# A change to a kernel

A Trainium2 kernel in raw Bass. Each change is traced through the code before it is run; then its result is given, and at the end why.

## The inputs

From the reference program:

~~~python
D_MODEL = 1024
BATCH = 1
SEQ = 512
DEPTH = 1
CHUNK = 64
Q_BLOCK = 128
SB_HEADS = 8
SB_HD = 64
SB_DIM = SB_HEADS * SB_HD
ML_HEADS = 4
ML_HD = 128
ML_DIM = ML_HEADS * ML_HD
CONV_W = 4
MEM_LEN = 256
MEM_HEADS = 4
MEM_HD = 128
MEM_DIM = MEM_HEADS * MEM_HD
N_BRANCH = 3
N_KEYS = 128
N_EXPERTS = N_KEYS * N_KEYS
PEER_HEADS = 8
PEER_QDIM = 256
PEER_HALF = PEER_QDIM // 2
PEER_TOPK = 16
PEER_BLOCK = 128
EPS = 1e-6
IN_COLS = 3 * SB_DIM + 3 * ML_DIM + 2 * ML_HEADS + ML_DIM + MEM_DIM + N_BRANCH * D_MODEL
kernel_name = "hybrid_stickbreak_mlstm_memxattn_peer"
_drawn_inputs = setup_inputs
def setup_inputs(seed: int = 0) -> dict:
    key = jax.random.key(seed)
    ks = jax.random.split(key, 26)
    def nrm(k, shape, scale):
        return jax.random.normal(k, shape, jnp.float32) * scale
    L = DEPTH
    return {
        "x": nrm(ks[0], (BATCH, SEQ, D_MODEL), 1.0),
        "mem": nrm(ks[1], (BATCH, MEM_LEN, D_MODEL), 1.0),
        "g_mix": 1.0 + nrm(ks[2], (L, D_MODEL), 0.1),
        "w_in": nrm(ks[3], (L, D_MODEL, IN_COLS), D_MODEL ** -0.5),
        "b_igate": nrm(ks[4], (L, ML_HEADS), 0.1),
        "b_fgate": 3.0 + nrm(ks[5], (L, ML_HEADS), 0.5),
        "conv_w": nrm(ks[6], (L, CONV_W, 2 * ML_DIM), 0.5),
        "conv_b": nrm(ks[7], (L, 2 * ML_DIM), 0.02),
        "ml_norm_g": 1.0 + nrm(ks[8], (L, ML_HD), 0.1),
        "mem_norm_g": 1.0 + nrm(ks[9], (L, D_MODEL), 0.1),
        "w_mem_kv": nrm(ks[10], (L, D_MODEL, 2 * MEM_DIM), D_MODEL ** -0.5),
        "q_norm_g": 1.0 + nrm(ks[11], (L, MEM_HD), 0.1),
        "k_norm_g": 1.0 + nrm(ks[12], (L, MEM_HD), 0.1),
        "w_sb_o": nrm(ks[13], (L, SB_DIM, D_MODEL), SB_DIM ** -0.5),
        "w_ml_o": nrm(ks[14], (L, ML_DIM, D_MODEL), ML_DIM ** -0.5),
        "w_mem_o": nrm(ks[15], (L, MEM_DIM, D_MODEL), MEM_DIM ** -0.5),
        "b_gate": nrm(ks[16], (L, N_BRANCH * D_MODEL), 0.1),
        "w_out": nrm(ks[17], (L, D_MODEL, D_MODEL), D_MODEL ** -0.5),
        "g_ffn": 1.0 + nrm(ks[18], (L, D_MODEL), 0.1),
        "w_peer_q": nrm(ks[19], (L, D_MODEL, PEER_HEADS * PEER_QDIM), D_MODEL ** -0.5),
        "peer_k1": nrm(ks[20], (L, PEER_HEADS, N_KEYS, PEER_HALF), PEER_HALF ** -0.5),
        "peer_k2": nrm(ks[21], (L, PEER_HEADS, N_KEYS, PEER_HALF), PEER_HALF ** -0.5),
        "peer_u": nrm(ks[22], (L, N_EXPERTS, D_MODEL), D_MODEL ** -0.5),
        "peer_v": nrm(ks[23], (L, N_EXPERTS, D_MODEL), 0.5),
    }
def setup_inputs(seed=0):
    import zlib
    import numpy as np
    out = dict(_drawn_inputs(seed))
    spreads = {}
    factors = {'b_igate': 64.0, 'conv_b': 3.348, 'q_norm_g': 3.16, 'k_norm_g': 3.259}
    for name, (base, spread) in spreads.items():
        noise = np.random.default_rng([zlib.crc32(name.encode()), seed]).standard_normal(out[name].shape)
        drawn = base * np.exp(spread * noise) if base else spread * noise
        out[name] = __import__('jax').numpy.asarray(drawn.astype(out[name].dtype))
    for name, factor in factors.items():
        out[name] = (out[name] * factor).astype(out[name].dtype)
    return out
~~~

## The kernel

This version passes the check below. Parts that the changes do not touch are left out, as marked.

~~~python
from contextlib import ExitStack
import concourse.bass as bass
import numpy as np
from concourse import mybir
F32 = mybir.dt.float32
F32R = mybir.dt.float32r
BF16 = mybir.dt.bfloat16
U32 = mybir.dt.uint32
ALU = mybir.AluOpType
ACT = mybir.ActivationFunctionType
AX = mybir.AxisListType
P = 128
T = 512
TT = T // P
D = 1024
KD = D // P
MEM = 256
MT = MEM // P
SBH, SBD = 8, 64
MLH = 4
NH = 4
HD = 128
BANK = 512
CAUSAL_AT = [0, 512, 1024, 896]
CAUSAL = 1280
EPS = 1e-6
HD_SCALE = HD ** -0.5
# ... lines 28 to 37 left out
RING, N_PRE = 0, NKEYS
N_TOP, PER_BLOCK = 52, 12
N_GATE = N_TOP + PER_BLOCK * (NBLK // 4)
PAIRS = SBH // 2
MASKED = -1.0e30
SPREAD = 128.0
KEEP = 1.0 - 1.0 / SPREAD
# ... lines 45 to 51 stand in the diff
        return
    eng.wait_ge(sem, value)
def build(nc, A, out, gates_dram, pre_dram, acts_dram):
    ctx = ExitStack()
    with ctx:
        def sb(name, cols, dt=F32, rows=P):
            return ctx.enter_context(nc.sbuf_tensor(name, [rows, cols], dt))
        def sem(name):
            return ctx.enter_context(nc.semaphore(name))
# ... lines 61 to 65 left out
        cols = sb("cols", NCOLS)
# ... lines 67 to 71 left out
        key_cols = sb("key_cols", 32)
# ... lines 73 to 75 left out
        def carve(name, at, size, dt=F32):
            assert at + size <= STORE, (name, at + size)
            with ExitStack() as held:
                if at:
                    held.enter_context(nc.sbuf_tensor("before_" + name, [P, at], F32))
                place[name] = held.enter_context(nc.sbuf_tensor(name, [P, size], dt))
            return place[name][:, :]
# ... lines 83 to 91 left out
        ml_v = carve("ml_v", 32768, TT * MLH * (HD + 1))
        ml_o = carve("ml_o", 34832, 2048)
        mem_q = carve("mem_q", 36880, 2048)
        y_sbT = carve("y_sbT", 38928, 2048)
# ... lines 96 to 104 stand in the diff
        ident_bf = carve("ident_bf", 51088, P, BF16)
        mask_bf = carve("mask_bf", 51152, P, BF16)
# ... lines 107 to 113 left out
        pre_stage = carve("pre_stage", 5120, 1024)
        y_ml = carve("y_ml", 22528, 2048)
        squares = carve("squares", 24576, 2048)
        mergedT = carve("mergedT", 22528, 4096)
        x_again = carve("x_again", 26624, 4096)
        y_r = carve_r("y_r", 30720, 12288)
# ... lines 120 to 152 left out
        xr4 = parts(xT_r, KD, T)
        mr4 = parts(memT_r, KD, MEM)
# ... lines 155 to 159 left out
        raw3 = w_raw.rearrange("p (s c) -> p s c", c=D)
        wr4 = w_r.rearrange("p (s w c) -> p s w c", s=2, w=2)
        projT3 = projT.rearrange("p (g t) -> p g t", t=T)
        mergedT3 = mergedT.rearrange("p (g t) -> p g t", t=T)
# ... lines 164 to 166 left out
        ml_v4 = ml_v.rearrange("p (t h c) -> p t h c", t=TT, c=HD + 1)
# ... lines 168 to 173 left out
        y_ml4 = y_ml.rearrange("p (t h c) -> p t h c", t=TT, c=HD)
        y_ml3 = y_ml.rearrange("p (t c) -> p t c", c=512)
        yT = [y.rearrange("p (g t) -> p g t", t=T) for y in (y_sbT, y_mlT, y_memT)]
        gate_s3 = gate_s.rearrange("p (s c) -> p s c", c=2 * T)
        conv_out = work[:, 0:1024].rearrange("p (s t) -> p s t", t=T)
# ... lines 179 to 190 stand in the diff
        top_v = top_lists[:, 0:1024].rearrange("p (t c) -> p t c", t=TT)
# ... lines 192 to 219 left out
        ps = ctx.enter_context(nc.psum_tensor("ps", [P, 8 * BANK], F32))
# ... lines 221 to 227 stand in the diff
        squared, rooted, scaled = sem("squared"), sem("rooted"), sem("scaled")
# ... lines 229 to 231 left out
        w_in = [sem(f"w_in{s}") for s in range(4)]
        w_hi_ready, w_lo_ready, item_done = sem("w_hi_ready"), sem("w_lo_ready"), sem("item_done")
        proj_out, n_out, pq_out, h_out, out_tile = sem("proj_out"), sem("n_out"), sem("pq_out"), sem("h_out"), sem("out_tile")
# ... lines 235 to 241 stand in the diff
        qk_squared, qk_rooted, qk_normed = sem("qk_squared"), sem("qk_rooted"), sem("qk_normed")
# ... lines 243 to 250 stand in the diff
        qkT_done, qkT_out = sem("qkT_done"), sem("qkT_out")
        ms_ready, mmax_ready, mexp_ready, mp_ready, mpT_done, mpT_out, my_done, my_out = (
            sem("ms_ready"), sem("mmax_ready"), sem("mexp_ready"), sem("mp_ready"), sem("mpT_done"),
            sem("mpT_out"), sem("my_done"), sem("my_out"))
# ... lines 255 to 279 left out
        def _(pool):
# ... lines 281 to 287 left out
            pool.affine_select(out=ident[:, :], in_=ident[:, :], compare_op=ALU.not_equal, fill=1.0, base=0,
                               pattern=[[-1, P]], channel_multiplier=1).then_inc(const_made, 1)
            pool.affine_select(out=neg_tri[:, :], in_=neg_tri[:, :], compare_op=ALU.is_ge, fill=0.0, base=0,
                               pattern=[[-1, P]], channel_multiplier=1).then_inc(const_made, 1)
            pool.affine_select(out=mask, in_=mask, compare_op=ALU.is_gt, fill=MASKED, base=0,
                               pattern=[[1, P]], channel_multiplier=-1).then_inc(const_made, 1)
            pool.iota(iota_top[:, :], pattern=[[1, TOPK]], base=0, channel_multiplier=0,
                      allow_small_or_imprecise_dtypes=True).then_inc(const_made, 1)
            def keep_causal(buf, done):
                for kt in range(TT):
                    block_ = buf[:, CAUSAL_AT[kt]:CAUSAL_AT[kt] + P]
                    ins = pool.affine_select(out=block_, in_=block_, compare_op=ALU.is_ge,
                                             fill=0.0, base=0, pattern=[[1, P]], channel_multiplier=-1)
                ins.then_inc(done, 1)
            def low_ws(base, count):
                def four(o, m):
                    for q in range(m):
                        n = base + q
                        pool.wait_ge(w_hi_ready, o * 4 + (n + 1))
                        pool.tensor_tensor(wr4[:, n % 2, 1, :], raw3[:, n % 4, :], wr4[:, n % 2, 0, :].bitcast(F32),
                                           ALU.subtract).then_inc(w_lo_ready, 1)
                if count >= 4:
                    with pool.Fori(0, count // 4) as o:
# ... lines 311 to 330 stand in the diff
                pool.wait_ge(u_hi, n + 1)
                pool.tensor_tensor(u2[n % 4][:, 1, :], u_raw[n % 4], u2[n % 4][:, 0, :].bitcast(F32),
                                   ALU.subtract).then_inc(u_lo, 1)
        @block.sync
        def _(sp):
            for i in range(TT):
# ... lines 337 to 356 stand in the diff
            sp.wait_ge(my_done, NH)
# ... lines 358 to 364 stand in the diff
            sp.dma_start(xa3, A["x"].rearrange("(t p) d -> p t d", p=P)).then_inc(xa_in, 16)
            for p in range(4, 12):
                load_item(I_BR + p, (I_BR + p) % 4)
                load_pre(p)
            def load_items(first, last):
                with sp.Fori((first - I_OUT) // 4, (last - I_OUT) // 4) as i:
# ... lines 371 to 373 left out
            sp.wait_ge(h_out, 2 * TT)
            sp.dma_start(keysT3, A["keysT"]).then_inc(keys_in, 16)
            load_items(I_PQ + 4, ITEMS)
            def load_u(n, s):
                if not isinstance(n, int) or n >= 4:
                    wait_low_u(sp, n - 4)
                sp.dma_start(u_raw[s], A["u"][n]).then_inc(u_in[s], 16)
            def load_v(n, s):
                at_least(sp, v_lo, n - 3)
                sp.dma_start(vr[:, s, :], A["v"][n]).then_inc(v_in[s], 16)
# ... lines 384 to 449 left out
        def _(pe):
            def turn(dst, src, rows_=P):
                return pe.transpose(dst, src, ident[0:rows_, 0:rows_])
            def take_item(n):
                pe.wait_ge(w_lo_ready, n + 1)
            def t_item(n, s, b, act, landed=None):
                take_item(n)
                for k in range(KD):
                    if landed is not None:
                        pe.wait_ge(landed, k + 1)
                    for ww, wa in PARTS:
                        ins = pe.matmul(bank(b), wr4[:, s, ww, k * P:(k + 1) * P], act[:, wa, k, :],
                                        start=k == 0 and ww + wa == 0, stop=k == KD - 1 and ww == 1)
                ins.then_inc(item_done, 1)
            def n_item(n, s, j, b0, act, tiles, landed=None):
                take_item(n)
                for k in range(2):
                    if landed is not None:
                        pe.wait_ge(landed, (2 * j + k) // 2 + 1)
                    for t in range(tiles):
                        for ww, wa in PARTS:
                            ins = pe.matmul(bank(b0 + t), act[:, wa, 2 * j + k, t * P:(t + 1) * P],
                                            wr4[:, s, ww, k * BANK:(k + 1) * BANK],
                                            start=j == 0 and k == 0 and ww + wa == 0,
                                            stop=j == 3 and k == 1 and ww == 1, skip_group_check=True)
                ins.then_inc(item_done, 1)
# ... lines 476 to 498 left out
            for b in range(4):
                if b == 0:
                    pe.wait_ge(memT_out, KD)
                elif b == 1:
                    pe.wait_ge(proj_out, I_IF)
                    pe.wait_ge(rows_made, 1)
                elif b >= 2:
                    pe.wait_ge(n_out, (b - 1) * TT)
                for j in range(4):
# ... lines 508 to 518 stand in the diff
                pe.wait_ge(y_out, PAIRS - 1)
                for i, r in enumerate((r_a, r_m)):
                    for t in range(TT):
                        at = (i * TT + t) * 4
                        ins = turn(bank(6)[:, at:at + 4], r[:, t * P:(t + 1) * P], 4)
                ins.then_inc(cols_turned, 1)
            def causal(s, kt, q0=None):
                q0 = kt if q0 is None else q0
                at = s * 3 * BANK + CAUSAL_AT[kt] + (q0 - kt) * P
                return ps[:, at:at + T - q0 * P]
            def part(buf, kt, q0=None, q1=TT):
                q0 = kt if q0 is None else q0
                return buf[:, CAUSAL_AT[kt] + (q0 - kt) * P:CAUSAL_AT[kt] + (q1 - kt) * P]
# ... lines 532 to 544 left out
            def sb_suffix(h):
# ... lines 546 to 552 left out
                ins.then_inc(suffix_done, 1)
            def sb_values(p):
                pe.wait_ge(a_ready, 2 * p + 2)
                at_least(pe, y_out, p)
                for kt in range(TT):
                    for h in range(2):
# ... lines 559 to 611 stand in the diff
            for h in range(NH):
                for t in range(TT):
                    ins = turn(bank(h)[:, t * P:(t + 1) * P], mem_q3[:, t, h * HD:(h + 1) * HD])
                ins.then_inc(qkT_done, 1)
            for h in range(NH):
                for t in range(MT):
# ... lines 618 to 624 stand in the diff
                for t in range(TT):
                    at = (h % 2) * 2 * BANK + t * MEM
                    ins = pe.matmul(ps[:, at:at + MEM], mem_qT3[:, h, t * P:(t + 1) * P], mem_kT3[:, h, :],
                                    start=True, stop=True)
# ... lines 629 to 635 stand in the diff
                for m in range(MT):
                    for t in range(TT):
                        ins = turn(bank(4 + m)[:, t * P:(t + 1) * P],
                                   probs[h % 2][:, t * MEM + m * P:t * MEM + (m + 1) * P])
# ... lines 640 to 664 stand in the diff
                        for k in range(4):
                            for ww, wa in PARTS:
                                at = (wa * 4 + k) * T
                                act = y_r[:, at:at + T] if isinstance(b, int) else y_r[:, bass.ds(b * 8 * T + at, T)]
                                ins = pe.matmul(bank(b0 + e), wr4[:, n % 2, ww, (e * 4 + k) * P:(e * 4 + k + 1) * P],
                                                act, start=k == 0 and ww + wa == 0, stop=k == 3 and ww == 1)
                    ins.then_inc(item_done, 1)
# ... lines 672 to 679 stand in the diff
                        n_item(n, n % 2, j, 4 * b, gr4, TT, landed=m_lo if b == 0 else None)
            take_item(I_PQ - 1)
            for t in range(TT):
# ... lines 683 to 687 left out
                ins.then_inc(item_done if t == TT - 1 else out_tile, 1)
# ... lines 689 to 794 left out
        def _(act):
# ... lines 796 to 821 left out
            def mem_norm():
# ... lines 823 to 825 left out
                act.activation(roots[:, TT:S_Q], sums[:, TT:S_Q], ACT.Sqrt, bias=eps_col[:, :],
                               scale=1.0 / D).then_inc(rooted, 1)
            def high_w(n, q):
                act.wait_ge(w_in[q], (n // 4 + 1) * 16 if isinstance(n, int) else n * 4 + (16 - 4 * q))
                at_least(act, item_done, n - 1)
                act.activation(wr4[:, q % 2, 0, :], raw3[:, q, :], ACT.Copy).then_inc(w_hi_ready, 1)
# ... lines 832 to 834 left out
            for k in range(KD):
                act.wait_ge(turned, k + 1)
                act.activation(xr4[:, 0, k, :], bank(k), ACT.Copy,
                               scale=cols[:, C_MIX + k:C_MIX + k + 1]).then_inc(xT_hi, 1)
            for n in range(4):
                act.wait_ge(item_done, n + 1)
                act.activation(projT3[:, n, :], bank(n), ACT.Copy, scale=SBD ** -0.5).then_inc(proj_out, 1)
# ... lines 842 to 844 left out
            with act.Fori(1, I_IF // 4) as i:
                for s in range(4):
                    act.wait_ge(item_done, i * 4 + (s + 1))
# ... lines 848 to 851 left out
            act.wait_ge(item_done, I_N)
# ... lines 853 to 855 left out
            for b in range(4):
                for j in range(4):
                    n = I_N + 4 * b + j + 2
                    high_w(n, n % 4)
                    if j >= 2:
# ... lines 861 to 871 stand in the diff
                act.wait_ge(z_ready, p + 1)
                for h in range(2):
                    step(act.activation(lk[h], region(h), ACT.Abs))
                for h in range(2):
                    act.wait_ge(act_step, steps[0] - 1)
                    step(act.activation(lk[h], lk[h], ACT.Exp, scale=-1.0))
                if p == 0:
                    act.wait_ge(rows_made, 1)
                    act.activation(r_m, r_m, ACT.Exp, scale=-1.0).then_inc(thr_made, 1)
                for h in range(2):
                    act.wait_ge(act_step, steps[0] - 1 + h)
                    act.activation(lk[h], lk[h], ACT.Ln, bias=1.0).then_inc(ln_ready, 1)
            def hi_part(h):
                act.wait_ge(keep_ready, h + 1)
                act.activation(lkr[0][h % 2], lk[h % 2], ACT.Copy).then_inc(keep_hi, 1)
            def exp_part(h):
                act.wait_ge(suffix_done, h + 1)
                at_least(act, y_done, h // 2)
                act.activation(aw[h % 2], region(h % 2), ACT.Exp).then_inc(a_ready, 1)
            def high_ws(*ns):
                for n in ns:
# ... lines 893 to 917 stand in the diff
                act.activation(mem_qT3[:, h, :], bank(h), ACT.Copy, scale=qg_scaled[:, 0:1]).then_inc(qkT_out, 1)
            act.wait_ge(qkT_done, NH + 1)
# ... lines 920 to 926 stand in the diff
                for t in range(TT):
                    at = (h % 2) * 2 * BANK + t * MEM
                    d = 8 + (h % 2) * 4 + t
                    ins = act.activation(probs[h % 2][:, t * MEM:(t + 1) * MEM], ps[:, at:at + MEM], ACT.Exp,
                                         bias=den[:, (h % 2) * 4 + t:(h % 2) * 4 + t + 1], accum_out=den[:, d:d + 1])
# ... lines 932 to 938 stand in the diff
                act.activation(probsT[:, h % 2, :, :], bank(4, 2).rearrange("p (m t) -> p m t", t=T),
# ... lines 940 to 945 stand in the diff
            act.wait_ge(mlT_out, MLH)
            act.activation(y_r[:, 4096:6144], y_mlT, ACT.Copy).then_inc(y_hi, 1)
            act.wait_ge(my_out, NH)
            act.wait_ge(y_lo, 2)
            act.activation(y_r[:, 8192:10240], y_memT, ACT.Copy).then_inc(y_hi, 1)
            def gate_of(b, i):
                act.wait_ge(pre_back[i], b * 16 + 16)
# ... lines 953 to 959 stand in the diff
                    gate_of(b, i)
# ... lines 961 to 968 left out
            for t in range(TT):
# ... lines 970 to 972 left out
                act.activation(roots[:, c_], sums[:, c_], ACT.Sqrt, bias=eps_col[:, :],
                               scale=1.0 / D).then_inc(h_rooted, 1)
            for k in range(KD):
                act.wait_ge(hT_done, k + 1)
                g_ = cols[:, C_FFN + k:C_FFN + k + 1]
                act.activation(hr4[:, 0, k, :], bank(k), ACT.Copy, scale=g_).then_inc(hT_hi, 1)
# ... lines 979 to 1056 left out
        def _(dve):
# ... lines 1058 to 1111 left out
            dve.tensor_tensor(r_m, r_b, r_max, ALU.add).then_inc(rows_made, 1)
            natural = [sb_v3, None, ml_o3, mem_q3]
            for b in range(4):
                conv(2 * b)
                conv(2 * b + 1)
                dve.wait_ge(item_done, I_N + 4 * b + 4)
                for t in range(TT):
                    src = bank(4 * (1 - b % 2) + t)
                    if b == 1:
                        ins = dve.tensor_copy(ml_v4[:, t, :, 0:HD], src.rearrange("p (h c) -> p h c", c=HD))
                    else:
                        ins = dve.tensor_copy(natural[b][:, t, :], src)
                    ins.then_inc(n_out, 1)
            dve.wait_ge(n_out, 4 * TT)
# ... lines 1126 to 1141 stand in the diff
            link(dve.reciprocal(rstd[:, S_Q:S_ML], roots[:, S_Q:S_ML]))
            def spread(col, n, m):
                return col.unsqueeze(2).broadcast_to([P, n, m])
            q_ = mem_q.rearrange("p (g c) -> p g c", c=HD)
# ... lines 1146 to 1151 stand in the diff
                dve.wait_ge(ln_ready, h + 1)
                dve.scalar_tensor_tensor(out=lk[h % 2], in0=region(h % 2), scalar=0.0, in1=lk[h % 2],
                                         op0=ALU.max, op1=ALU.add).then_inc(keep_ready, 1)
            def low_part(h):
                dve.wait_ge(keep_hi, h + 1)
                dve.tensor_tensor(lkr[1][h % 2], lk[h % 2], lkr[0][h % 2].bitcast(F32), ALU.subtract).then_inc(keep_lo, 1)
# ... lines 1158 to 1195 stand in the diff
                base = h % 2 * 3 * BANK
                d_ = ps[:, base:base + 2 * BANK].rearrange("p (a b) -> p a b", b=BANK)[:, :, HD:2 * HD + 2:HD + 1]
                m_ = key_cols[:, 16 + h:32:4].rearrange("p (a b) -> p a b", b=2)
                o_ = den[:, 0:4].rearrange("p (a b) -> p a b", b=2)
                link(dve.scalar_tensor_tensor(out=o_, in0=d_, scalar=-1.0, in1=m_, op0=ALU.mult, op1=ALU.max))
                link(dve.tensor_tensor(o_, o_, d_, ALU.max))
                link(dve.reciprocal(den[:, 4:8], den[:, 0:4]))
                for t in range(TT):
# ... lines 1204 to 1233 stand in the diff
                dve.tensor_reduce(den[:, n4:n4 + 4], ps[:, (h % 2) * 2 * BANK:(h % 2 + 1) * 2 * BANK].rearrange(
                    "p (t m) -> p t m", m=MEM), AX.X, ALU.max, negate=True).then_inc(mmax_ready, 1)
            def mem_share(h):
                n4 = (h % 2) * 4
                dve.wait_ge(mexp_ready, h + 1)
                link(dve.reciprocal(den[:, 16 + n4:20 + n4], den[:, 8 + n4:12 + n4]))
                p_ = probs[h % 2].rearrange("p (t m) -> p t m", m=MEM)
# ... lines 1241 to 1252 stand in the diff
                    mem_share(h + 2)
            for b in (1, 2):
# ... lines 1255 to 1268 stand in the diff
                    dve.wait_ge(br_used, b * 8 + (g + 1))
                    dve.tensor_tensor(m_, m_, g_, ALU.add).then_inc(gated, 1)
            def merged_lo(q):
# ... lines 1272 to 1278 stand in the diff
                gate_branch(2, i)
# ... lines 1280 to 1283 left out
            def add_x(b, t):
                c_ = slice(b * BANK, (b + 1) * BANK)
                dve.tensor_tensor(h3[:, t, c_], bank(4 * b + t), xa3[:, t, c_], ALU.add).then_inc(h_out, 1)
            def norm_h(t):
# ... lines 1288 to 1290 left out
                dve.tensor_scalar(hs3[:, t, :], h3[:, t, :], rstd[:, c_], None, ALU.mult).then_inc(h_normed, 1)
            dve.wait_ge(item_done, I_OUT + 4)
# ... lines 1293 to 1303 left out
            for k in range(KD):
                g_ = cols[:, C_FFN + k:C_FFN + k + 1]
# ... lines 1306 to 1313 left out
            def top16(vals, idx, width, src, src2):
                n = len(vals)
                def at(x, g):
# ... lines 1317 to 1501 left out
    acts_dram = nc.dram_tensor("acts_out", (N_PRE - RING, P, T), F32, kind="Internal").ap()
# ... lines 1503 to 1505 left out
~~~

## The check

Each version is built for the chip and then run in the instruction-level simulator with its race detector on. The run must end, and the outputs must be finite and agree with the reference within bounds. A version can fail by a data race, a semaphore race, a deadlock, NaN or inf, wrong values, a read of memory that it has not written, or a refusal by the build. The simulator fills memory that was never written with NaN and refuses most reads of bytes that still belong to an earlier tile.

## Change 1, to the kernel above

~~~diff
--- before.py
+++ after.py
@@ -45,7 +45,15 @@
 I_T, I_IF, I_N, I_KV, I_G, I_BR, I_OUT, I_PQ = 0, 16, 18, 34, 42, 66, 78, 86
 ITEMS = 102
 PARTS = ((0, 0), (0, 1), (1, 0))
-EXP_AFTER, TURN_AFTER = (10, 20, 31, 42), (20, 31, 42, 49)
+KV_AT = (34, 35, 37, 38, 40, 41, 43, 44)
+GATES_IN_KV = 4
+def gate_at(m):
+    return I_KV + 2 + 3 * m if m < GATES_IN_KV else I_G + m
+def weights_of(n):
+    if n in KV_AT:
+        return I_KV + KV_AT.index(n)
+    return I_G + (n - I_KV - 2) // 3 if I_KV <= n < I_G + GATES_IN_KV else n
+EXP_AFTER, TURN_AFTER = (10, 20, 31, 42), (20, 32, 43, 49)
 C_MIX, C_MEM, C_FFN, C_BGATE, C_CONVW, C_CONVB, C_MLG, C_QG, C_KG, NCOLS = 0, 8, 16, 24, 48, 80, 88, 89, 90, 91
 def at_least(eng, sem, value):
     if isinstance(value, int) and value <= 0:
@@ -96,9 +104,9 @@
         y_mlT = carve("y_mlT", 40976, 2048)
         y_memT = carve("y_memT", 43024, 2048)
         rows = carve("rows", 40976, 4096)
+        r_all = carve("r_all", 40976, 2048)
         work = carve("work", 45072, 5120)
         memT_r = carve_r("memT_r", 46096, 4096)
-        sel = carve("sel", 50192, 512)[0:4, :]
         tri_r = carve_r("tri_r", 50704, P)
         ones_r = carve_r("ones_r", 50832, P)
         mask = carve("mask", 50960, P)
@@ -179,12 +187,13 @@
         lk = [work[:, 0:CAUSAL], work[:, CAUSAL:2 * CAUSAL]]
         lkr = [(x[:, 0:CAUSAL], x[:, CAUSAL:2 * CAUSAL]) for x in (lk_hi, lk_lo)]
         aw = [work[:, 2 * CAUSAL:3 * CAUSAL], work[:, 3 * CAUSAL:4 * CAUSAL]]
+        ew = lk + aw
         probs = [work[:, 0:1024], work[:, 1024:2048]]
         probsT = work[:, 2048:4096].rearrange("p (s m t) -> p s m t", s=2, t=T)
         def row(n):
             return rows[0:4, n * T:(n + 1) * T]
         r_abs, r_f, r_lf, r_b, r_a, r_max, r_m, r_zero = (row(n) for n in range(8))
-        sel3 = sel.rearrange("p (h c) -> p h c", c=P)
+        r_all3 = r_all.rearrange("p (h t) -> p h t", t=T)
         S_X, S_Q, S_K, S_ML, S_H = 0, 6, 22, 30, 46
         sc3 = scores.rearrange("p (s c) -> p s c", c=TT * NKEYS)
         pick = [picks[:, n * 2048:(n + 1) * 2048] for n in range(2)]
@@ -221,7 +230,7 @@
         def bank(b, n=1):
             return ps[:, b * BANK:(b + n) * BANK]
         const_set, const_made = sem("const_set"), sem("const_made")
-        sel_made = sem("sel_made")
+        max_out, max_in = sem("max_out"), sem("max_in")
         params_in, keys_in, xa_in = sem("params_in"), sem("keys_in"), sem("xa_in")
         x_in = [sem(f"x_in{i}") for i in range(TT)]
         mem_in = sem("mem_in")
@@ -235,7 +244,7 @@
         pre_out, sig_done, br_used, gated = sem("pre_out"), sem("sig_done"), sem("br_used"), sem("gated")
         pre_stored = [sem(f"pre_stored{s}") for s in range(2)]
         pre_back = [sem(f"pre_back{s}") for s in range(4)]
-        y_hi, y_lo, m_zero, m_hi, m_lo = sem("y_hi"), sem("y_lo"), sem("m_zero"), sem("m_hi"), sem("m_lo")
+        y_hi, y_lo, m_hi, m_lo = sem("y_hi"), sem("y_lo"), sem("m_hi"), sem("m_lo")
         if_ln = sem("if_ln")
         rows_made, thr_made, cols_turned, cols_out = sem("rows_made"), sem("thr_made"), sem("cols_turned"), sem("cols_out")
         q_scaled, conv_done, silu_done, sig_o = sem("q_scaled"), sem("conv_done"), sem("silu_done"), sem("sig_o")
@@ -243,8 +252,8 @@
         z_ready, ln_ready, keep_ready = sem("z_ready"), sem("ln_ready"), sem("keep_ready")
         sb_consts, keep_hi, keep_lo = sem("sb_consts"), sem("keep_hi"), sem("keep_lo")
         suffix_done, a_ready, y_done, y_out = sem("suffix_done"), sem("a_ready"), sem("y_done"), sem("y_out")
-        s_ready, d_ready, e_ready, w_ready, w_masked, num_done, num_out = (
-            sem("s_ready"), sem("d_ready"), sem("e_ready"), sem("w_ready"), sem("w_masked"), sem("num_done"),
+        s_ready, d_ready, e_ready, e_masked, w_ready, num_done, num_out = (
+            sem("s_ready"), sem("d_ready"), sem("e_ready"), sem("e_masked"), sem("w_ready"), sem("num_done"),
             sem("num_out"))
         ml_squared, ml_rooted, ml_normed, mlT_done, mlT_out = (
             sem("ml_squared"), sem("ml_rooted"), sem("ml_normed"), sem("mlT_done"), sem("mlT_out"))
@@ -311,20 +320,11 @@
                         four(o, 4)
                 if count % 4:
                     four(count // 4, count % 4)
-            pool.memset(sel, 0.0).then_inc(sel_made, 1)
-            pool.wait_ge(sel_made, 1)
-            pool.affine_select(out=sel3, in_=sel3, compare_op=ALU.not_equal, fill=1.0, base=0,
-                               pattern=[[-1, 4], [0, P]], channel_multiplier=1).then_inc(sel_made, 1)
-            low_ws(0, I_G + 19)
+            low_ws(0, I_G + 18)
             for h in range(MLH):
-                pool.wait_ge(w_ready, h + 1)
-                keep_causal(lk[h % 2], w_masked)
-                if h >= 1:
-                    low_ws(I_G + 18 + h, 1)
-            low_ws(I_G + 22, 4)
-            pool.wait_ge(mlT_done, MLH)
-            pool.memset(mergedT, 0.0).then_inc(m_zero, 1)
-            low_ws(I_BR + 2, ITEMS - I_BR - 2)
+                pool.wait_ge(e_ready, h + 1)
+                keep_causal(ew[h], e_masked)
+            low_ws(I_G + 18, ITEMS - I_G - 18)
             pool.iota(iota3, pattern=[[1, NKEYS], [0, PAIR]], base=0, channel_multiplier=0,
                       allow_small_or_imprecise_dtypes=True).then_inc(const_made, 1)
             for n in range(N_TOP):
@@ -337,20 +337,28 @@
                 sp.dma_start(xs3[:, i, :], A["x"][i * P:(i + 1) * P, :]).then_inc(x_in[i], 16)
             def load_item(n, s):
                 at_least(sp, w_lo_ready, n - 3)
-                sp.dma_start(raw3[:, s, :], A["w"][n]).then_inc(w_in[s], 16)
+                w = weights_of(n) if isinstance(n, int) else n
+                sp.dma_start(raw3[:, s, :], A["w"][w]).then_inc(w_in[s], 16)
             load_item(0, 0)
             sp.dma_start(cols[:, :], A["cols"]).then_inc(params_in, 16)
             sp.dma_start(bif[:, :], A["bif"]).then_inc(params_in, 16)
             for s in range(1, 4):
                 load_item(s, s)
             sp.dma_start(mems3, A["mem"].rearrange("(t p) d -> p t d", p=P)).then_inc(mem_in, 16)
-            with sp.Fori(1, (I_G + 2) // 4) as i:
+            with sp.Fori(1, (I_KV + 2) // 4) as i:
                 for s in range(4):
                     load_item(i * 4 + s, s)
-            load_item(I_G + 2, 0)
-            load_item(I_G + 3, 1)
+            sp.wait_ge(rows_made, 1)
+            sp.dma_start(acts_dram[0, 0:4, :], r_max).then_inc(max_out, 16)
+            loaded = I_KV + 2
             for m in range(24):
-                load_item(I_G + m + 4, (I_G + m) % 4)
+                while loaded <= gate_at(m) + 4:
+                    load_item(loaded, loaded % 4)
+                    loaded += 1
+                if m == 1:
+                    sp.wait_ge(max_out, 16)
+                    sp.dma_start(r_all, acts_dram[0, 0:4, :].rearrange("h t -> (h t)").partition_broadcast(P)
+                                 ).then_inc(max_in, 16)
                 sp.wait_ge(pre_out, m + 1)
                 sp.dma_start(pre_dram[m // 2, :, (m % 2) * T:(m % 2 + 1) * T],
                              pre_stage[:, (m % 2) * T:(m % 2 + 1) * T]).then_inc(pre_stored[m % 2], 16)
@@ -358,7 +366,7 @@
             for s in range(2):
                 sp.wait_ge(pre_stored[s], 12 * 16)
             def load_pre(p):
-                at_least(sp, gated, 2 * p - 6)
+                at_least(sp, br_used if p < 8 else gated, 2 * p - (6 if p < 8 else 14))
                 sp.dma_start(gate_s3[:, p % 4, :], pre_dram[p]).then_inc(pre_back[p % 4], 16)
             for p in range(4):
                 load_pre(p)
@@ -508,11 +516,19 @@
                     n = I_N + 4 * b + j
                     n_item(n, n % 2, j, 4 * (1 - b % 2), xr4, TT)
             pe.wait_ge(n_out, 3 * TT)
+            def gate_item(m):
+                at_least(pe, pre_out, m)
+                n = gate_at(m)
+                t_item(n, n % 2, 7, xr4)
             for b in range(2):
+                if b == 1:
+                    pe.wait_ge(n_out, 4 * TT)
                 for j in range(4):
-                    n = I_KV + 4 * b + j
-                    n_item(n, n % 2, j, 4 + MT * b, mr4, MT)
-            pe.wait_ge(n_out, 4 * TT + MT)
+                    n = KV_AT[4 * b + j]
+                    n_item(n, n % 2, j, (4, 2)[b], mr4, MT)
+                    if j % 2:
+                        gate_item(2 * b + j // 2)
+            pe.wait_ge(n_out, 5 * TT)
             pe.wait_ge(sb_consts, 4)
             def turn_rows():
                 pe.wait_ge(thr_made, 1)
@@ -559,53 +575,42 @@
                         ins = pe.matmul(bank(6)[half(h), kt * P:T], sb_v3[:, kt, (2 * p + h) * SBD:(2 * p + h + 1) * SBD],
                                         part(aw[h], kt), start=kt == 0, stop=kt == TT - 1)
                 ins.then_inc(y_done, 1)
-            def gate_item(m):
-                at_least(pe, pre_out, m)
-                n = I_G + m
-                t_item(n, n % 2, 7, xr4)
             for p in range(PAIRS):
+                m = GATES_IN_KV + 3 * p
                 sb_scores(p)
-                if p == 0:
-                    pe.wait_ge(n_out, 5 * TT)
-                gate_item(4 * p)
+                gate_item(m)
                 if p >= 1:
                     sb_values(p - 1)
-                gate_item(4 * p + 1)
+                gate_item(m + 1)
                 if p == PAIRS - 1:
                     turn_rows()
                 sb_suffix(2 * p)
-                gate_item(4 * p + 2)
                 sb_suffix(2 * p + 1)
-                gate_item(4 * p + 3)
+                gate_item(m + 2)
             pe.wait_ge(cols_out, 1)
             sb_values(PAIRS - 1)
-            gate_item(4 * PAIRS)
+            gate_item(16)
             pe.wait_ge(silu_done, 8)
-            pe.wait_ge(sel_made, 2)
-            pe.wait_ge(y_out, PAIRS)
             def ml_scores(h):
                 at_least(pe, num_out, h - 1)
-                at_least(pe, d_ready, h)
-                pe.matmul(bank(6), sel3[:, h, :], r_max, start=True, stop=True)
                 for kt in range(TT):
                     ins = pe.matmul(causal(h % 2, kt), projT3[:, 12 + h, kt * P:(kt + 1) * P],
                                     projT3[:, 8 + h, kt * P:T], start=kt != 3, stop=True, skip_group_check=True)
                 ins.then_inc(s_ready, 1)
             def ml_values(h):
-                pe.wait_ge(w_masked, h + 1)
+                pe.wait_ge(w_ready, h + 1)
                 for t in range(TT):
                     at = (h % 2 * 3 + t // 2) * BANK + (t % 2) * (HD + 1)
                     for kt in range(t + 1):
-                        ins = pe.matmul(ps[:, at:at + HD + 1], part(lk[h % 2], kt, t, t + 1), ml_v4[:, kt, h, :],
+                        ins = pe.matmul(ps[:, at:at + HD + 1], part(ew[h], kt, t, t + 1), ml_v4[:, kt, h, :],
                                         start=kt == 0, stop=kt == t)
                 ins.then_inc(num_done, 1)
-            ml_scores(0)
-            ml_scores(1)
-            gate_item(17)
-            for h in range(MLH):
+            for h in (0, 2):
+                ml_scores(h)
+                ml_scores(h + 1)
+                gate_item(17 + h)
                 ml_values(h)
-                if h + 2 < MLH:
-                    ml_scores(h + 2)
+                ml_values(h + 1)
                 gate_item(18 + h)
             pe.wait_ge(qk_normed, 1)
             pe.wait_ge(num_out, MLH)
@@ -618,7 +623,7 @@
                     ins = turn(bank(4 + h // 2)[:, (h % 2 * MT + t) * P:(h % 2 * MT + t + 1) * P],
                                mem_k3[:, t, h * HD:(h + 1) * HD])
             ins.then_inc(qkT_done, 1)
-            gate_item(22)
+            gate_item(21)
             pe.wait_ge(qkT_out, NH + 1)
             def mem_scores(h):
                 at_least(pe, mexp_ready, h - 1)
@@ -629,7 +634,14 @@
                 ins.then_inc(ms_ready, 1)
             mem_scores(0)
             mem_scores(1)
-            gate_item(23)
+            gate_item(22)
+            def turn_ml():
+                pe.wait_ge(ml_normed, 1)
+                pe.wait_ge(mexp_ready, NH)
+                for h in range(MLH):
+                    for t in range(TT):
+                        ins = turn(bank(h)[:, t * P:(t + 1) * P], y_ml4[:, t, h, :])
+                    ins.then_inc(mlT_done, 1)
             for h in range(NH):
                 pe.wait_ge(mp_ready, h + 1)
                 at_least(pe, mpT_out, h)
@@ -640,25 +652,23 @@
                 ins.then_inc(mpT_done, 1)
                 if h + 2 < NH:
                     mem_scores(h + 2)
+                elif h == 2:
+                    gate_item(23)
+                else:
+                    turn_ml()
                 pe.wait_ge(mpT_out, h + 1)
                 at_least(pe, my_out, h)
                 for m in range(MT):
                     ins = pe.matmul(bank(6), mem_v3[:, m, h * HD:(h + 1) * HD], probsT[:, h % 2, m, :],
                                     start=m == 0, stop=m == MT - 1)
                 ins.then_inc(my_done, 1)
-            pe.wait_ge(ml_normed, 1)
-            pe.wait_ge(mexp_ready, NH)
-            for h in range(MLH):
-                for t in range(TT):
-                    ins = turn(bank(h)[:, t * P:(t + 1) * P], y_ml4[:, t, h, :])
-                ins.then_inc(mlT_done, 1)
             def branch(b):
                 pe.wait_ge(y_lo, b + 1)
                 for i in range(4):
-                    n, b0 = I_BR + i, (4 + 2 * i) % 8
+                    n, b0 = I_BR + i, 2 * i
                     take_item(b * 4 + n)
                     if isinstance(b, int) and b == 0:
-                        pe.wait_ge(*((mpT_out, NH), (my_out, NH), (mlT_out, 2), (mlT_out, MLH))[i])
+                        pe.wait_ge(*((mlT_out, 2), (mlT_out, MLH), (mpT_out, NH), (my_out, NH))[i])
                     else:
                         pe.wait_ge(br_used, b * 8 + (2 * i - 6))
                     for e in range(2):
@@ -672,8 +682,8 @@
             branch(0)
             with pe.Fori(1, 3) as b:
                 branch(b)
-            pe.wait_ge(br_used, 24)
             for b in range(2):
+                pe.wait_ge(br_used, 20 + 4 * b)
                 for j in range(4):
                     n = I_OUT + 4 * b + j
                     if n < I_PQ - 1:
@@ -861,11 +871,13 @@
                         g = 2 * b + j - 2
                         act.wait_ge(conv_done, g + 1)
                         act.activation(projT3[:, 8 + g, :], conv_out[:, g % 2, :], ACT.Silu).then_inc(silu_done, 1)
-            for n in range(I_KV + 2, I_G + 2):
+            for n in range(I_KV + 2, gate_at(2) + 4):
                 high_w(n, n % 4)
             act.wait_ge(qk_squared, 2)
             act.activation(roots[:, S_Q:S_ML], sums[:, S_Q:S_ML], ACT.Sqrt, bias=eps_col[:, :],
                            scale=1.0 / HD).then_inc(qk_rooted, 1)
+            high_w(I_G + 4, (I_G + 4) % 4)
+            high_w(I_G + 5, (I_G + 5) % 4)
             def region(s):
                 return ps[:, s * 3 * BANK:s * 3 * BANK + CAUSAL]
             def ln_pair(p):
@@ -893,25 +905,24 @@
                     high_w(n, n % 4)
             for p in range(PAIRS):
                 ln_pair(p)
+                n = I_G + GATES_IN_KV + 3 * p + 2
                 hi_part(2 * p)
-                high_ws(I_G + 4 * p + 2)
+                high_ws(n)
                 hi_part(2 * p + 1)
-                high_ws(I_G + 4 * p + 3)
+                high_ws(n + 1)
                 exp_part(2 * p)
-                high_ws(I_G + 4 * p + 4)
                 exp_part(2 * p + 1)
-                high_ws(I_G + 4 * p + 5)
-            high_ws(I_G + 4 * PAIRS + 2)
+                high_ws(n + 2)
             for h in range(MLH):
                 act.wait_ge(d_ready, h + 1)
-                act.activation(lk[h % 2], lk[h % 2], ACT.Exp, scale=-1.0).then_inc(e_ready, 1)
-                if h >= 1:
-                    high_ws(I_G + 18 + h)
+                act.activation(ew[h], ew[h], ACT.Exp, scale=-1.0).then_inc(e_ready, 1)
+            high_ws(I_G + 18, I_G + 19)
             act.activation(ml_o, ml_o, ACT.Sigmoid).then_inc(sig_o, 1)
-            high_ws(I_G + 22, I_G + 23)
+            high_ws(I_G + 20, I_G + 21)
             act.wait_ge(ml_squared, 1)
             act.activation(roots[:, S_ML:S_H], sums[:, S_ML:S_H], ACT.Sqrt, bias=eps_col[:, :],
                            scale=1.0 / HD).then_inc(ml_rooted, 1)
+            high_ws(I_G + 22)
             act.wait_ge(qk_normed, 1)
             for h in range(NH):
                 act.wait_ge(qkT_done, h + 1)
@@ -920,7 +931,7 @@
             act.activation(mem_kT, bank(4, 2), ACT.Copy, scale=cols[:, C_KG:C_KG + 1]).then_inc(qkT_out, 1)
             act.wait_ge(y_out, PAIRS)
             act.activation(y_r[:, 0:2048], y_sbT, ACT.Copy).then_inc(y_hi, 1)
-            high_ws(I_G + 24)
+            high_ws(I_G + 23)
             def mem_exp(h):
                 act.wait_ge(mmax_ready, h + 1)
                 at_least(act, mpT_done, h - 1)
@@ -932,7 +943,7 @@
                 ins.then_inc(mexp_ready, 1)
             mem_exp(0)
             mem_exp(1)
-            high_ws(I_G + 25)
+            high_ws(I_G + 24)
             for h in range(NH):
                 act.wait_ge(mpT_done, h + 1)
                 at_least(act, my_done, h - 1)
@@ -940,6 +951,8 @@
                                ACT.Copy).then_inc(mpT_out, 1)
                 if h + 2 < NH:
                     mem_exp(h + 2)
+                elif h == 2:
+                    high_ws(I_G + 25)
             for h in range(MLH):
                 act.wait_ge(mlT_done, h + 1)
                 act.activation(yT[1][:, h, :], bank(h), ACT.Copy, scale=cols[:, C_MLG:C_MLG + 1]).then_inc(mlT_out, 1)
@@ -953,7 +966,7 @@
                 act.activation(gate_s3[:, i, :], gate_s3[:, i, :], ACT.Sigmoid).then_inc(sig_done, 1)
                 high_w(b * 4 + (I_BR + i + 2), (I_BR + i + 2) % 4)
             def merged_hi(q):
-                act.wait_ge(gated, 18 + 2 * q)
+                act.wait_ge(gated, 10 + 2 * q)
                 act.activation(merged_r[:, q * D:(q + 1) * D], mergedT[:, q * D:(q + 1) * D], ACT.Copy).then_inc(m_hi, 1)
             with act.Fori(0, 2) as b:
                 for i in range(4):
@@ -1126,16 +1139,24 @@
             link(dve.tensor_tensor(qk_squares[:, 0:2048], mem_q, mem_q, ALU.mult))
             dve.tensor_reduce(sums[:, S_Q:S_K], qk_squares[:, 0:2048].rearrange("p (g c) -> p g c", c=HD), AX.X,
                               ALU.add).then_inc(qk_squared, 1)
+            def take_gate(m):
+                dve.wait_ge(item_done, gate_at(m) + 1)
+                at_least(dve, pre_stored[m % 2], m // 2 * 16)
+                dve.tensor_scalar(pre_stage[:, (m % 2) * T:(m % 2 + 1) * T], bank(7),
+                                  cols[:, C_BGATE + m:C_BGATE + m + 1], None, ALU.add).then_inc(pre_out, 1)
             def take_kv(t):
-                dve.wait_ge(item_done, I_KV + 4 * (t // MT) + 4)
+                dve.wait_ge(item_done, KV_AT[4 * (t // MT) + 3] + 1)
                 dst = mem_k3 if t < MT else mem_v3
-                dve.tensor_copy(dst[:, t % MT, :], bank(4 + t)).then_inc(n_out, 1)
+                dve.tensor_copy(dst[:, t % MT, :], bank((4, 2)[t // MT] + t % MT)).then_inc(n_out, 1)
+            take_gate(0)
             take_kv(0)
             take_kv(1)
             dve.wait_ge(n_out, 4 * TT + MT)
             link(dve.tensor_tensor(qk_squares[:, 2048:3072], mem_k, mem_k, ALU.mult))
             dve.tensor_reduce(sums[:, S_K:S_ML], qk_squares[:, 2048:3072].rearrange("p (g c) -> p g c", c=HD), AX.X,
                               ALU.add).then_inc(qk_squared, 1)
+            take_gate(1)
+            take_gate(2)
             take_kv(2)
             take_kv(3)
             dve.wait_ge(qk_rooted, 1)
@@ -1146,6 +1167,7 @@
             k_ = mem_k.rearrange("p (g c) -> p g c", c=HD)
             dve.tensor_tensor(q_, q_, spread(rstd[:, S_Q:S_K], 16, HD), ALU.mult)
             dve.tensor_tensor(k_, k_, spread(rstd[:, S_K:S_ML], 8, HD), ALU.mult).then_inc(qk_normed, 1)
+            take_gate(3)
             def region(s):
                 return ps[:, s * 3 * BANK:s * 3 * BANK + CAUSAL]
             def keep(h):
@@ -1158,38 +1180,40 @@
             def take_y(p):
                 dve.wait_ge(y_done, p + 1)
                 dve.tensor_copy(yT[0][:, p, :], bank(6)).then_inc(y_out, 1)
-            def take_gate(m):
-                dve.wait_ge(item_done, I_G + m + 1)
-                at_least(dve, pre_stored[m % 2], m // 2 * 16)
-                dve.tensor_scalar(pre_stage[:, (m % 2) * T:(m % 2 + 1) * T], bank(7),
-                                  cols[:, C_BGATE + m:C_BGATE + m + 1], None, ALU.add).then_inc(pre_out, 1)
+            def decay(h):
+                if h == 0:
+                    dve.wait_ge(max_in, 16)
+                    dve.wait_ge(cols_out, 1)
+                dve.wait_ge(*((suffix_done, SBH - 1 + h) if h < 2 else (y_done, PAIRS)))
+                for kt in range(TT):
+                    ins = dve.tensor_scalar(ew[h][:, CAUSAL_AT[kt]:CAUSAL_AT[kt] + T - kt * P],
+                                            r_all3[:, h, kt * P:T],
+                                            key_cols[:, kt * 4 + h:kt * 4 + h + 1], 0.0, ALU.subtract, ALU.max)
+                ins.then_inc(d_ready, 1)
             for p in range(PAIRS):
-                take_gate(4 * p)
+                m = GATES_IN_KV + 3 * p
+                take_gate(m)
                 keep(2 * p)
                 keep(2 * p + 1)
                 low_part(2 * p)
                 if p >= 1:
                     take_y(p - 1)
+                take_gate(m + 1)
                 low_part(2 * p + 1)
-                take_gate(4 * p + 1)
                 if p == PAIRS - 1:
                     dve.wait_ge(cols_turned, 1)
                     dve.tensor_copy(key_cols[:, :], bank(6)[:, 0:32]).then_inc(cols_out, 1)
-                take_gate(4 * p + 2)
-                take_gate(4 * p + 3)
+                    decay(0)
+                    decay(1)
+                take_gate(m + 2)
             take_y(PAIRS - 1)
-            take_gate(4 * PAIRS)
-            def decay(h):
+            decay(2)
+            decay(3)
+            take_gate(16)
+            def weigh(h):
+                dve.wait_ge(e_masked, h + 1)
                 dve.wait_ge(s_ready, h + 1)
-                at_least(dve, num_done, h - 1)
-                for kt in range(TT):
-                    ins = dve.tensor_scalar(lk[h % 2][:, CAUSAL_AT[kt]:CAUSAL_AT[kt] + T - kt * P],
-                                            bank(6)[:, kt * P:T],
-                                            key_cols[:, kt * 4 + h:kt * 4 + h + 1], 0.0, ALU.subtract, ALU.max)
-                ins.then_inc(d_ready, 1)
-            def weigh(h):
-                dve.wait_ge(e_ready, h + 1)
-                dve.scalar_tensor_tensor(out=lk[h % 2], in0=region(h % 2), scalar=HD_SCALE, in1=lk[h % 2],
+                dve.scalar_tensor_tensor(out=ew[h], in0=region(h % 2), scalar=HD_SCALE, in1=ew[h],
                                          op0=ALU.mult, op1=ALU.mult).then_inc(w_ready, 1)
             def divide(h):
                 dve.wait_ge(num_done, h + 1)
@@ -1204,30 +1228,26 @@
                     at = (h % 2 * 3 + t // 2) * BANK + (t % 2) * (HD + 1)
                     ins = dve.tensor_scalar(y_ml4[:, t, h, :], ps[:, at:at + HD], den[:, 4 + t:5 + t], None, ALU.mult)
                 ins.then_inc(num_out, 1)
-            decay(0)
-            decay(1)
-            weigh(0)
-            weigh(1)
-            take_gate(17)
-            for h in range(MLH):
+            for h in (0, 2):
+                weigh(h)
+                weigh(h + 1)
+                take_gate(17 + h)
                 divide(h)
-                if h + 2 < MLH:
-                    decay(h + 2)
-                    weigh(h + 2)
-                take_gate(18 + h)
+                divide(h + 1)
+                if h == 0:
+                    take_gate(18)
             dve.wait_ge(num_out, MLH)
             link(dve.tensor_tensor(squares, y_ml, y_ml, ALU.mult))
             dve.tensor_reduce(sums[:, S_ML:S_H], squares.rearrange("p (g c) -> p g c", c=HD), AX.X,
                               ALU.add).then_inc(ml_squared, 1)
+            take_gate(20)
             dve.wait_ge(ml_rooted, 1)
             link(dve.reciprocal(rstd[:, S_ML:S_H], roots[:, S_ML:S_H]))
             y_ = y_ml.rearrange("p (g c) -> p g c", c=HD)
             link(dve.tensor_tensor(y_, y_, spread(rstd[:, S_ML:S_H], 16, HD), ALU.mult))
             dve.wait_ge(sig_o, 1)
             dve.tensor_tensor(y_ml, y_ml, ml_o, ALU.mult).then_inc(ml_normed, 1)
-            take_gate(22)
-            dve.wait_ge(y_hi, 1)
-            dve.tensor_tensor(y_r[:, 2048:4096], y_sbT, y_r[:, 0:2048].bitcast(F32), ALU.subtract).then_inc(y_lo, 1)
+            take_gate(21)
             def mem_max(h):
                 n4 = (h % 2) * 4
                 dve.wait_ge(ms_ready, h + 1)
@@ -1241,12 +1261,16 @@
                 dve.tensor_tensor(p_, p_, spread(den[:, 16 + n4:20 + n4], 4, MEM), ALU.mult).then_inc(mp_ready, 1)
             mem_max(0)
             mem_max(1)
+            dve.wait_ge(y_hi, 1)
+            dve.tensor_tensor(y_r[:, 2048:4096], y_sbT, y_r[:, 0:2048].bitcast(F32), ALU.subtract).then_inc(y_lo, 1)
             mem_share(0)
             mem_share(1)
-            take_gate(23)
+            take_gate(22)
             for h in range(NH):
                 if h + 2 < NH:
                     mem_max(h + 2)
+                elif h == 2:
+                    take_gate(23)
                 dve.wait_ge(my_done, h + 1)
                 dve.tensor_copy(yT[2][:, h, :], bank(6)).then_inc(my_out, 1)
                 if h + 2 < NH:
@@ -1255,14 +1279,15 @@
                 dve.wait_ge(y_hi, b + 1)
                 dve.tensor_tensor(y_r[:, b * 4096 + 2048:(b + 1) * 4096], (y_sbT, y_mlT, y_memT)[b],
                                   y_r[:, b * 4096:b * 4096 + 2048].bitcast(F32), ALU.subtract).then_inc(y_lo, 1)
-            dve.wait_ge(m_zero, 1)
             def gate_branch(b, i):
                 dve.wait_ge(item_done, b * 4 + (I_BR + i + 1))
                 dve.wait_ge(sig_done, b * 4 + (i + 1))
                 for e in range(2):
                     g = 2 * i + e
                     g_ = gate_s3[:, i, e * T:(e + 1) * T]
-                    dve.tensor_tensor(g_, bank((4 + g) % 8), g_, ALU.mult).then_inc(br_used, 1)
+                    dve.tensor_tensor(mergedT3[:, g, :] if b == 0 else g_, bank(g), g_, ALU.mult).then_inc(br_used, 1)
+                if b == 0:
+                    return
                 for e in range(2):
                     g = 2 * i + e
                     g_, m_ = gate_s3[:, i, e * T:(e + 1) * T], mergedT3[:, g, :]
@@ -1272,7 +1297,7 @@
                 dve.wait_ge(m_hi, q + 1)
                 dve.tensor_tensor(merged_r[:, 4096 + q * D:4096 + (q + 1) * D], mergedT[:, q * D:(q + 1) * D],
                                   merged_r[:, q * D:(q + 1) * D].bitcast(F32), ALU.subtract).then_inc(m_lo, 1)
-            with dve.Fori(0, 2) as b:
+            for b in range(2):
                 for i in range(4):
                     gate_branch(b, i)
             for i in range(4):
~~~

### Trace

1. Hunks in order.
- Item maps `KV_AT`, `gate_at`, `weights_of`, and new `TURN_AFTER`.
- `r_all` at 40976 (2048 columns) is carved and `sel` dropped.
- `ew = lk + aw`. Semaphores: `max_out`, `max_in`, `e_masked` in; `sel_made`, `m_zero`, `w_masked` out.
- Pool: `low_ws` split at 60, masks on `ew[h]`, no memsets.
- SP: permuted loads, `r_max` bounced through `acts_dram[0]`, new `load_pre` waits.
- PE: gates among KV items, KV banks 4,5 then 2,3; three gates per pair; ml heads in pairs; `turn_ml` moved; branch banks `2*i`; out waits 20 and 24.
- ACT: moved `high_w`, `merged_hi` waits 10+2q.
- DVE: moved gates, `decay` from SBUF, `weigh` after the mask, branch 0 writes `mergedT`.

2. Item map. `gate_at` gives 36, 39, 42, 45, then 46 for m=4 (I_G=42). `KV_AT` fills 34,35,37,38,40,41,43,44. `weights_of`: 34→34, 36→42, 37→36, 39→43, 42→44, 44→41, 45→45, 46→46. The Fori loads 4..35, whose weights are the identity. Every weight is loaded once.

3. Loads against raw slots. m=0 loads 36..40; item 40 waits `w_lo_ready` 37, so item 36's raw slot is free. m=1 loads 41..43, m=2 to 46, m=3 to 49, m=4 item 50, m=23 item 69. The next load is `I_BR + 4` = 70. Does m=1 block? Item 43 waits for low 39, whose high waits `item_done` 38, which PE reaches without gate 1. No cycle.

4. ACT highs: 36..45, 46, 47, then 48..50, 51..53, 54..56, 57..59, then 60,61 / 62,63 / 64 / 65 / 66 / 67, and the branches start at 68. None is missing. Pool lows are 0..59, then 60..101: `low_ws(60, 42)` runs ten fours and a two, and its last wait is 40+62=102. Slots hold because each trip of the Fori advances by 4 items and `n` already includes the base.

5. KV stage banks. Gate 0 uses bank 7, last held by the b=2 natural items and drained at `n_out` 12; KV 4,5 likewise. KV banks 2,3 held the b=3 items; `if b == 1: pe.wait_ge(n_out, 4 * TT)` covers them. `sb_scores(0)` overwrites banks 0-5 and sits behind `n_out, 5 * TT` = 16+4.

6. KV stage progress. PE gate 1 waits `pre_out` 1, which `take_gate(0)` gives after item 36. Gate 2 waits 2: DVE passes `take_kv(0)`, `take_kv(1)` on `item_done` 39, then `take_gate(1)` on 40. Gate 3 waits 3 from `take_gate(2)` on 43. `take_kv(2)` needs 45, met after item 44. `qk_rooted` needs ACT past high 45, which waits `item_done` 44. High 47 needs item 45, and that needs only `pre_out` 3. Closed.

7. Pair loop, p=0 and p=3. High 48 waits 47, so item 46 (gate 4); high 49 waits for item 47, which precedes the suffixes. DVE takes gate m+1 before `low_part(2p+1)`, and PE issues gate m+1 before the suffixes. At p=3, `turn_rows` needs `y_out` 3, and `take_y(2)` precedes `take_gate(14)`. `decay(0)` waits `suffix_done` 7 and `decay(1)` waits 8; PE reaches both before gate 15. `sb_values(3)` needs `cols_out`, already given before the decays. High 59 waits for item 57, issued after suffix 7. No cycle.

8. `r_all` covers rows 0-3, which include `r_b`. Is `r_b` still needed when the DMA lands? Its last printed read is the addition that increments `rows_made`; SP waits for that before the store and for `max_out` 16 before the reload. `r_a`, `r_max`, `r_m` are rows 4-6, from 43024, outside. The full 16 means landed data, as the Trainium skill's DMA page on completion semaphores states; `decay(0)` waits `max_in` 16. `y_mlT` is written after `mlT_done`, which follows `ml_normed` and thus the decays. Shape 4x512 flattened gives 2048, matching `p (h t)`.

9. Do earlier writes hit this region or `pre_stage`, now filled sooner? `qk_squares`, `xs3` and `mems3` have their places in left-out lines; this cannot be settled here. The printed carves show no conflict.

10. `ew[2]`, `ew[3]` are `aw`, last read by `sb_values(3)`; decays 2 and 3 wait `y_done` PAIRS. `lk[0]` and `lk[1]` were last read by DVE's `low_part`, and their bytes by PE in suffixes 6 and 7; decays 0 and 1 wait `suffix_done` 7 and 8, which follow both. Chain: `d_ready`→Exp→`e_ready`→mask→`e_masked`→`weigh`→`w_ready`→PE. Masking before multiplying leaves the same zeros, with finite scores. The sb exponentials leave banks 0-5 before `a_ready` 8, awaited by PE.

11. Pool holds low 60 until all four masks. Could PE's need for item 60 be part of a cycle? Masks need only d/e, produced before `take_gate(16)`; item 59 is already lowered. Scores 2 and 3 wait `num_out` 1 and 2 from divides 0 and 1. DVE divides before `take_gate(18)`, PE issues values before gate 18: consistent. Gate 20 follows values 3; `take_gate(20)` follows `ml_squared`, and high 62 needs item 60 only.

12. Mem stage. Gate 21 needs `pre_out` 21, given before the `ml_rooted` wait. Gate 22 needs 22. Gate 23 at h=2 has high 65 and `take_gate(22)` ahead; ACT's high 67 waits for item 65 after the third probsT copy, and DVE takes gate 23 before `my_done` 3. `turn_ml` uses banks 0-3 behind `mexp_ready` NH. `probs` and `probsT` overlay `ew`, but PE's `num_out` MLH precedes mem scores.

13. Branch. Banks 0,1 wait `mlT_out` 2; 2,3 wait 4; 4,5 `mpT_out`; 6,7 `my_out`, and `take_gate(23)` precedes that on DVE. DVE reads `bank(g)`, matching 2i+e. `mergedT` overlays `y_ml`/`squares`: `item_done` follows `turn_ml` on PE, where matmuls complete in order, and the zeroing is unnecessary because b=0 writes every g. Later branches read it behind `br_used` b*8+g+1.

14. Counts. `gated` totals 16. `merged_hi(0)` waits 10 (8 of b=1, 2 of b=2) and q=3 waits 16. `load_pre(4)` waits `br_used` 2; p=8 waits `gated` 2, p=11 waits 8: each is the previous use of its slot. Out items in banks 0-3 wait 20 (16+4), 4-7 wait 24. All match.

15. `TURN_AFTER` is consumed in left-out lines. `acts_dram[0]` is reused later, after DVE has passed `max_in`. New decay operands are all SBUF on DVE; Pool touches SBUF only.

16. No fault follows from printed lines. The riskiest new access is the broadcast into `r_all` over dead rows, closed by `sp.wait_ge(rows_made, 1)`, `max_out` and `max_in`. What remains is the hidden placements and `TURN_AFTER`. The forecast is a pass.

Verdict before the run: it passes the check (chance of passing: 82 in 100).

### Result

The version passed the check.

## Why change 1 passed

A near version deadlocked:

~~~text
DeadlockException: Deadlock detected!
simulate(): machine quiescent with 42 timeline(s) still parked — deadlock:
  core 0 I-2394: parked on SemWait { wait: SyncWait { sync_type: semaphore, id: 128, ant_name: Some("w_lo_ready"), wait_mode: sem_ge_imm, wait_value: Some(47), wait_reg: None }, receive_overhead_ns: 29 }
  core 0 I-2411: parked on Devi
~~~

From that version to this one:

~~~diff
--- before.py
+++ after.py
@@ -877,4 +877,6 @@
             act.activation(roots[:, S_Q:S_ML], sums[:, S_Q:S_ML], ACT.Sqrt, bias=eps_col[:, :],
                            scale=1.0 / HD).then_inc(qk_rooted, 1)
+            high_w(I_G + 4, (I_G + 4) % 4)
+            high_w(I_G + 5, (I_G + 5) % 4)
             def region(s):
                 return ps[:, s * 3 * BANK:s * 3 * BANK + CAUSAL]
~~~

The easiest place to break is the hand-off of weight items around the key/value stage. ACT must convert every item once and in order, because Pool counts: `pool.wait_ge(w_hi_ready, o * 4 + (n + 1))`. The loop `range(I_KV + 2, gate_at(2) + 4)` covers items 36 to 45, and the pair loop starts at `n = I_G + GATES_IN_KV + 3 * p + 2`, which is 48 for p=0. Items 46 and 47 come only from `high_w(I_G + 4, ...)` and `high_w(I_G + 5, ...)`.

The near version lacks exactly those two lines. Its message names a wait for `w_lo_ready` at 47. In the code two waits ask for that count: `take_item(46)` on PE, which is gate 4, and SP's load of item 50. Either one means that item 46 was never lowered. The rest of the cycle is read from the code. Pool waits for `w_hi_ready` 47. ACT has given 46 and is held in `hi_part(0)` or before it, since that waits for `keep_ready` 1. DVE would give it in `keep(0)`, which stands behind `take_gate(4)` and its `item_done` 47. PE cannot give that without item 46. ACT's next conversion, 48, comes only after `hi_part(0)`.

In this version both conversions precede `ln_pair(0)`. They wait for `item_done` 45 and 46, which PE reaches through item 45 without either of them. The rule comes from the code; the message supplies the wait that was never met.

The trace in hindsight. The forecast was right. Step 4 decided it by listing the high conversions as "36..45, 46, 47, then 48..50" with none missing. Step 6 supported it: high 47 needs item 45, and that needs only `pre_out` 3. Recounted, both hold. Step 4 did not say that the next conversion stands behind `hi_part(0)`. Step 9 (hidden placements) and step 15 (`TURN_AFTER`, later use of `acts_dram[0]`) rested on left-out lines; the pass settles them for this check only, not for the chip.

To carry over. When a change reorders or splits a stream of items passed between engines by counts, list each engine's item numbers across every loop boundary for gaps. Then check that each conversion is issued before any wait that needs that item's result.
